# A change to a kernel

A Trainium2 kernel in Tile. Each change is traced through the code before it is run; then its result is given, and at the end why.

## The inputs

From the reference program:

~~~python
D_MODEL = 1024
BATCH = 1
SEQ = 256
DEPTH = 2
N_A_LAYERS = DEPTH // 2
N_B_LAYERS = DEPTH - N_A_LAYERS
D_FF = 2816
MOBA_HEADS = 16
MOBA_HEAD_DIM = D_MODEL // MOBA_HEADS
MOBA_BLOCK = 256
MOBA_TOPK = 3
MOBA_Q_CHUNK = 64
REL_BUCKETS = 32
REL_MAX_DIST = 128
MLA_HEADS = 16
MLA_Q_LORA = 384
MLA_KV_LORA = 256
MLA_NOPE = 64
MLA_ROPE = 32
MLA_V = 64
MLA_QK = MLA_NOPE + MLA_ROPE
ATTN_Q_BLOCK = 128
ROPE_BASE = 10000.0
EPS = 1e-6
NEG = -1e30
kernel_name = "yoco_moba_mla_macaron_adaln"
_drawn_inputs = setup_inputs
def setup_inputs(seed: int = 0) -> dict:
    key = jax.random.key(seed)
    ks = iter(jax.random.split(key, 32))
    D, F = D_MODEL, D_FF
    NA, NB = N_A_LAYERS, N_B_LAYERS
    def nrm(shape, fan_in, mult=1.0):
        return jax.random.normal(next(ks), shape, jnp.float32) * (mult * fan_in ** -0.5)
    def gain(shape):
        return 1.0 + 0.02 * jax.random.normal(next(ks), shape, jnp.float32)
    def small(shape, s=0.02):
        return s * jax.random.normal(next(ks), shape, jnp.float32)
    x = jax.random.normal(next(ks), (BATCH, SEQ, D), jnp.float32)
    c = jax.random.normal(next(ks), (BATCH, D), jnp.float32)
    offsets = jax.random.randint(next(ks), (BATCH,), 0, 1024, dtype=jnp.int32)
    positions = offsets[:, None] + jnp.arange(SEQ, dtype=jnp.int32)[None, :]
    return {
        "x": x,
        "c": c,
        "positions": positions,
        "ada_w": nrm((DEPTH, D, 9 * D), D, 0.5),
        "ada_b": small((DEPTH, 9 * D)),
        "norm_g": gain((DEPTH, 3, D)),
        "ffn_w_gate": nrm((DEPTH, 2, D, F), D),
        "ffn_w_up": nrm((DEPTH, 2, D, F), D),
        "ffn_w_down": nrm((DEPTH, 2, F, D), F),
        "rel_bias": small((REL_BUCKETS, MOBA_HEADS), 0.5),
        "moba_w_qkv": nrm((NA, D, 3 * MOBA_HEADS * MOBA_HEAD_DIM), D),
        "moba_q_g": gain((NA, MOBA_HEAD_DIM)),
        "moba_k_g": gain((NA, MOBA_HEAD_DIM)),
        "moba_w_o": nrm((NA, MOBA_HEADS * MOBA_HEAD_DIM, D), MOBA_HEADS * MOBA_HEAD_DIM),
        "kv_ada_w": nrm((D, 2 * D), D, 0.5),
        "kv_ada_b": small((2 * D,)),
        "kv_norm_g": gain((D,)),
        "w_dkv": nrm((D, MLA_KV_LORA + MLA_ROPE), D),
        "kv_a_norm_g": gain((MLA_KV_LORA,)),
        "w_uk": nrm((MLA_KV_LORA, MLA_HEADS * MLA_NOPE), MLA_KV_LORA),
        "w_uv": nrm((MLA_KV_LORA, MLA_HEADS * MLA_V), MLA_KV_LORA),
        "mla_k_g": gain((MLA_QK,)),
        "mla_w_dq": nrm((NB, D, MLA_Q_LORA), D),
        "mla_q_a_norm_g": gain((NB, MLA_Q_LORA)),
        "mla_w_uq": nrm((NB, MLA_Q_LORA, MLA_HEADS * MLA_QK), MLA_Q_LORA),
        "mla_q_g": gain((NB, MLA_QK)),
        "mla_w_o": nrm((NB, MLA_HEADS * MLA_V, D), MLA_HEADS * MLA_V),
    }
def setup_inputs(seed=0):
    import zlib
    import numpy as np
    out = dict(_drawn_inputs(seed))
    spreads = {}
    factors = {'ada_b': 2.707,
     'norm_g': 8.0,
     'moba_q_g': 8.0,
     'moba_k_g': 8.0,
     'kv_ada_b': 8.0,
     'kv_norm_g': 8.0,
     'kv_a_norm_g': 22.368,
     'mla_k_g': 23.12,
     'mla_q_a_norm_g': 8.0,
     'mla_q_g': 8.0}
    for name, (base, spread) in spreads.items():
        noise = np.random.default_rng([zlib.crc32(name.encode()), seed]).standard_normal(out[name].shape)
        drawn = base * np.exp(spread * noise) if base else spread * noise
        out[name] = __import__('jax').numpy.asarray(drawn.astype(out[name].dtype))
    for name, factor in factors.items():
        out[name] = (out[name] * factor).astype(out[name].dtype)
    return out
~~~

## The kernel

This version passes the check below. Parts that the changes do not touch are left out, as marked.

~~~python
import bisect
import heapq
import math
from contextlib import ExitStack, contextmanager
import concourse.bass as bass
import concourse.tile as tile
from concourse import mybir
from concourse.masks import make_identity
from concourse._compat import with_exitstack
F32 = mybir.dt.float32
F32R = mybir.dt.float32r
BF16 = mybir.dt.bfloat16
I32 = mybir.dt.int32
AF = mybir.ActivationFunctionType
ALU = mybir.AluOpType
AX = mybir.AxisListType
PSUM = bass.MemoryType.PSUM
DRAM = bass.MemoryType.DRAM
P = 128
D = 1024
KD = D // P
S = 256
NT = S // P
F = 2816
KF = F // P
FB = 512
MERGED = ((0, 0), (0, 1), (1, 0), (1, 1))
B1 = 6
FIRST_A = 1024
H = 16
DH = 64
GH = 4
NG = H // GH
QL = 384
KVL = 256
RO = 32
HR = RO // 2
QK = 96
EPS = 1e-6
NEG = -1e30
NB = 32
BUCKET_EDGES = [19, 21, 24, 27, 31, 35, 40, 46, 52, 59, 67, 77, 87, 99, 113]
ROPE_INV = [1.0, 0.5623413324356079, 0.3162277638912201, 0.17782793939113617,
# ... lines 44 to 50 left out
MAGIC = 12582912.0
LOOK = 1
LAG = 11
SIDE_TO = 6
ROPE_AT = 9
HOOKS = (3, 7)
CHAIN = 4.5
T_WAIT = 5.6
TQ_WAIT = 5.4
TK_WAIT = 4.6
S_WAIT = 2.4
PT_WAIT = 5.0
AV_WAIT = 2.6
LAT_WAIT = 5.0
G_WAIT = 2.6
BIAS_WAIT = 3.0
MOBA_PACE = 98.0
FFN_PACE = 172.0
NORMS = [(0, 0), (0, 1), (0, 2), (1, 0), (1, 1), (1, 2), "kv"]
NK = KD * len(NORMS)
def vectors():
    for layer in range(2):
        for sub in range(3):
            if (layer, sub) == (1, 1):
                yield "kv", 0
                yield "kv", 1
            for i in range(3):
                yield (layer, sub), i
# ... lines 79 to 114 left out
def lay_out(v):
    import numpy as np
    def tiled(w, kt):
        return w.reshape(kt, P, -1).transpose(1, 0, 2).reshape(-1)
    out = {"w": np.concatenate([
        tiled(np.concatenate([v[n][at][k0 * P:(k0 + kt) * P, c:c + cols] for n, at, c in parts], axis=1), kt)
        for parts, k0, kt, cols in weight_tiles()])}
# ... lines 122 to 124 left out
    mats, cols, rows = [], np.zeros((P, 3, NK), np.float32), []
# ... lines 126 to 135 left out
    gains = np.concatenate([v["norm_g"].reshape(6 * KD, P), v["kv_norm_g"].reshape(KD, P)])
# ... lines 137 to 139 left out
    more = [v["c"].reshape(KD, P).T, pos.view(np.float32).reshape(NT, P).T]
    for n in ("moba_q_g", "moba_k_g"):
        more.append(np.tile(v[n][0], 2)[:, None])
    for g in (v["mla_q_g"][0], v["mla_k_g"]):
        more += [np.concatenate([g[:DH], np.ones(P - DH, np.float32)])[:, None], np.tile(g[None, DH:], (P, 1))]
# ... lines 145 to 148 left out
    out["tab"] = np.concatenate([*[np.tile(x, (4, 1)) for x in (table[1:], table[:-1], end)], *keys], axis=1)
# ... lines 150 to 152 left out
def bcast_row(ap, n, parts=P):
    return bass.AP(tensor=ap.tensor, offset=ap.offset, ap=[[0, parts], [1, n]])
WAKE = 100.0
SWITCH = 95.0
COLD = 5600.0
TABLE = 1280.0
RATE = 330.0
FIRST_RATE = 405.0
FLIGHT = 8
HELD = 40e3
SOON = 600.0
MARGIN = 400.0
GATE_MARGIN = 3000.0
ROUND_OF_ORDER = 4
ENGINES = ("PE", "DVE", "Activation", "Pool", "SP")
def elements(ap):
    return math.prod(c for _, c in ap.ap[1:])
def duration(i, aps):
    kind, e = type(i).__name__, i.engine.name
    n = max([elements(x) for x in aps] or [0])
    if kind == "InstDMACopy":
        return (700.0 if e == "Pool" else 330.0), 0.0
    if e == "PE":
        if kind != "InstMatmult":
            return 12.0, 12.0
        cols, dt = elements(aps[-1]), i.ins[0].dtype
        if i.is_transpose:
            c = 109.0
        elif dt == F32R:
            c = max(256, cols) / 2.4 + 13.3
        elif dt == F32:
            c = 114.0 if aps[-1].ap[0][1] == DH else 2 * max(112.0, cols / 1.2 + 2.5)
        else:
            c = max(29.0, cols / 2.4 + 7.0)
        return c, c + 165.0
    psum = any(x.tensor.space == PSUM for x in aps)
    if e == "DVE":
        if kind == "InstTensorScalarPtr":
            full = len([x for x in aps if elements(x) == n]) > 2
            d = 205.0 + (1.05 if full else 0.54) * n if n > 8 else 155.0
            if aps[-1].tensor.dtype == mybir.dt.bfloat16 and n > 8:
                d = 267.0 + 0.42 * n
        elif kind == "InstTensorCopy":
# ... lines 196 to 198 left out
        else:
            d = 155.0 + 1.09 * n if kind in ("InstISA", "InstCustomDveAnt") else 150.0 + 1.045 * n
        return max(d - 83.0, 40.0), d
    if e == "Activation":
        d = (165.0 if psum else 195.0) + 0.845 * n + 95.0 * (len(aps) - 2) + 15.0 * (len(i.outs) > 1)
        return d - 110.0, d
    if e == "Pool":
# ... lines 206 to 211 left out
class Order:
    def __init__(self, nc, tc, rank, held, late, anchor):
        self.tc, self.rank, self.held = tc, rank, held
        self.tiles = {t.name: t for t in tc.info.tiles}
        self.ins, self.pre, self.aps = [], [], []
        self.uses, self.opened = {}, {}
        closed, seen, masks = [], {}, {}
        for i in nc.cur_bb.bb.instructions:
            kind = type(i).__name__
            if kind == "BassTilePoolBoundary":
                if i.op == "release":
                    closed.append(i.bass_pool_name)
                else:
                    self.opened[i.bass_pool_name] = list(closed)
            elif kind != "InstRegisterMove":
                self.add(i, seen, masks)
        n = len(self.ins)
        self.eng = [i.engine.name for i in self.ins]
        self.dma = [type(i).__name__ == "InstDMACopy" for i in self.ins]
        self.cost = [duration(i, a) for i, a in zip(self.ins, self.aps)]
        self.table = [{"Silu": "s", "Sin": "s", "Exp": "e"}.get(str(getattr(i, "func", "")).rsplit(".", 1)[-1])
                      if e == "Activation" else None for i, e in zip(self.ins, self.eng)]
        self.succ, self.after = [[] for _ in range(n)], [[] for _ in range(n)]
        self.npre = [len(p) for p in self.pre]
        for j, p in enumerate(self.pre):
            for i in p:
                self.succ[i].append(j)
        index = {i.name: k for k, i in enumerate(self.ins)}
# ... lines 240 to 264 left out
    def add(self, i, seen, masks):
        me, pre, aps = len(self.ins), set(), []
        for out, xs in ((False, i.ins), (True, i.outs)):
            for ap in [x.bass_ap for x in xs if getattr(x, "bass_ap", None) is not None]:
                aps.append(ap)
                t = self.tiles.get(ap.tensor.name)
                if t is None:
                    continue
                if t.space == DRAM:
                    p0, m = ap.offset, 1
                    p1 = p0 + sum(abs(s) * (c - 1) for s, c in ap.ap) + 1
                elif t.space == PSUM:
                    p0, p1, m = 0, P, 1
                else:
                    size = math.prod(ap.tensor.shape[1:])
                    p0 = ap.offset // size
                    p1 = p0 + ap.ap[0][1]
                    key = ap.offset % size, tuple(tuple(d) for d in ap.ap[1:])
                    if key not in masks:
                        m = 1 << key[0]
                        for step, count in reversed(key[1]):
                            one = m
                            for j in range(1, count if step else 1):
                                m |= one << (step * j)
                        masks[key] = m
                    m = masks[key]
                mine = seen.setdefault(t.name, [])
                for j, w, q0, q1, m2 in mine:
                    if (w or out or t.space == PSUM) and j != me and q0 < p1 and p0 < q1 and m & m2:
                        pre.add(j)
                if out:
                    mine[:] = [u for u in mine if not (p0 <= u[2] and u[3] <= p1 and u[4] | m == m)]
                mine.append((me, out, p0, p1, m))
                us = self.uses.setdefault(t.name, [])
                if us[-1:] != [me]:
                    us.append(me)
        self.ins.append(i)
        self.pre.append(pre)
        self.aps.append(aps)
    def transfer(self, k):
        a, o = self.aps[k][0], self.aps[k][-1]
        run = 4 * min(x.ap[-1][1] if x.ap[-1][0] == 1 else 1 for x in (a, o))
        eff = 1.0 if run >= 1024 else 0.93 if run >= 512 else 0.5 if run >= 128 else 0.03
        return 4 * elements(o) * o.ap[0][1] / (RATE * eff)
    def needs(self, pe_time):
        need = [1e12] * len(self.ins)
        for k in range(len(self.ins) - 1, -1, -1):
            then = [need[s] for s in self.succ[k]]
            then += [need[self.uses[self.next_tile[t]][0]] for t in self.tiles_of[k] if t in self.next_tile]
            d = min(then) - WAKE if then else 1e12
            d -= 2200.0 + self.transfer(k) if self.dma[k] else self.cost[k][1]
            if self.eng[k] == "PE" and not (type(self.ins[k]).__name__ == "InstMatmult" and self.ins[k].is_transpose):
                d = min(d, pe_time[k])
            need[k] = min([d] + [need[s] - 1.0 for s in self.after[k]])
# ... lines 319 to 327 left out
        at = dict.fromkeys(self.rings, 0)
# ... lines 329 to 347 left out
        def consider(k):
            r = ready[k]
            for t in self.tiles_of[k]:
                if t not in granted:
                    waiting.setdefault(t, []).append(k)
                    if t not in asked:
                        asked[t] = True
                        grant(self.ring[t])
                    return
                r = max(r, granted[t] + (WAKE if granted[t] else 0.0))
            r = ready[k] = max(r, self.held.get(self.ins[k].name, 0.0))
            heapq.heappush(known[self.eng[k]], (r, k))
# ... lines 360 to 466 left out
    def apply(self):
        info = mybir.DependencyInfo(mybir.DependencyClass.NoSync, mybir.DependencyReason.DATA)
        for ks in self.work_out()[1].values():
            for a, b in zip(ks, ks[1:]):
                self.tc.add_manual_dep(self.ins[b], self.ins[a].name, info, reason="order")
@with_exitstack
def trunk(ctx: ExitStack, tc: tile.TileContext, a: dict, out: bass.AP):
    nc = tc.nc
    cp = ctx.enter_context(tc.tile_pool(name="cp", bufs=1))
    rawp = ctx.enter_context(tc.tile_pool(name="rawp", bufs=3))
    splitp = ctx.enter_context(tc.tile_pool(name="splitp", bufs=8))
    adap = ctx.enter_context(tc.tile_pool(name="adap", bufs=3))
    modp = ctx.enter_context(tc.tile_pool(name="modp", bufs=2))
    hp = ctx.enter_context(tc.tile_pool(name="hp", bufs=1))
    tp = ctx.enter_context(tc.tile_pool(name="tp", bufs=2))
    sp = ctx.enter_context(tc.tile_pool(name="sp", bufs=8))
    dp = ctx.enter_context(tc.tile_pool(name="dp", bufs=1, space=DRAM))
    ps_mm = ctx.enter_context(tc.tile_pool(name="ps_mm", bufs=4, space=PSUM))
    ps_tr = ctx.enter_context(tc.tile_pool(name="ps_tr", bufs=3, space=PSUM))
    ps_ada = ctx.enter_context(tc.tile_pool(name="ps_ada", bufs=1, space=PSUM))
    uid = [0]
    def nm(s):
        uid[0] += 1
        return f"{s}_{uid[0]}"
# ... lines 491 to 494 left out
    def later(us, fn):
        uid[0] += 1
        bisect.insort(pend, (clock[0] + us, uid[0], fn))
    def run_next():
        assert pend
        was, busy[0] = busy[0], True
        pend.pop(0)[2]()
        busy[0] = was
    def until(cond):
        while not cond():
            run_next()
    def pe(us):
        clock[0] += us
        if busy[0]:
            return
        while pend and pend[0][0] <= clock[0]:
            run_next()
        while pace[0] and clock[0] >= pace[1]:
            pace[1] += pace[0]
            ada(1)
    def drain():
        while pend:
            run_next()
    first_rank, held, late, last_ffn = {}, {}, set(), []
    @contextmanager
    def noted(names):
        n = len(nc.cur_bb.bb.instructions)
        yield
        names.update(i.name for i in nc.cur_bb.bb.instructions[n:])
    @contextmanager
    def ranked(j):
        names = set()
        with noted(names):
            yield
        first_rank.update((n, j) for n in names)
    ident = cp.tile([P, P], F32, name="ident")
    make_identity(nc, ident)
    ones_r = cp.tile([P, P], F32R, name="ones_r")
    ones = ones_r.bitcast(F32)
    nc.vector.memset(ones, 1.0)
    ident_b = cp.tile([P, P], BF16, name="ident_b")
    nc.vector.tensor_copy(ident_b, ident)
    mhalf = cp.tile([P, 8], F32, name="mhalf")
    nc.vector.memset(mhalf, -0.5)
    xs = [cp.tile([P, D], F32, name=f"x{t}") for t in range(NT)]
    pos_f = a["positions"].rearrange("o s -> (o s)")
    all_cols = cp.tile([P, 3 * NK + KD + NT + 4 + 2 * RO], F32, name="cols")
# ... lines 542 to 546 left out
    cols, cact = all_cols[:, :3 * NK].rearrange("p (i c) -> p i c", i=3), places["c"]
    m_cols = cp.tile([P, 2, NK], F32, name="m_cols")
    c_b = cp.tile([P, D], F32, name="c_b")
    def split(src, n):
        hi = splitp.tile([P, n], F32R, tag="hi", name=nm("hi"))
        lo = splitp.tile([P, n], F32R, tag="lo", name=nm("lo"))
        nc.scalar.activation(hi, src, AF.Copy)
        nc.vector.tensor_tensor(lo, src, hi.bitcast(F32), op=ALU.subtract)
        return hi, lo
    def col_slice(i, key, k0=0, n=KD):
        c0 = NORMS.index(key) * KD + k0
        return (m_cols if i < 2 else cols)[:, i, c0:c0 + n]
    def column(key, i, k, wt):
        c = NORMS.index(key) * KD + k
        nc.vector.tensor_tensor_reduce(wt, wt, c_b, 1.0, cols[:, i, c:c + 1], op0=ALU.mult, op1=ALU.add,
                                       accum_out=m_cols[:, i, c:c + 1])
    def scale_col(key, k0=0, n=KD):
        s = col_slice(1, key, k0, n)
        nc.vector.scalar_tensor_tensor(s, s, 1.0, col_slice(2, key, k0, n), op0=ALU.add, op1=ALU.mult)
    mods = {}
    ready = set()
    def mod(*key):
        until(lambda: key in ready)
        return mods.get(key)
    def ada_tile(j, k):
        wt = adap.tile([P, D], F32, tag="adaw", name=nm("adaw"))
        nc.sync.dma_start(wt, a["ada"][j, k])
        return wt
    def ada_cols(j, key, i):
        for k in range(KD):
            column(key, i, k, ada_tile(j, k))
            if k < KD - 1:
                yield
        if i:
            scale_col(key)
        ready.add((key, ("sh", "sc")[i]))
        yield
    def ada_gate(j, key, row):
        for k in range(KD):
            with noted(late if key == (1, 2) else set()):
                if k == 0:
                    acc = adap.tile([P, D], F32, tag="acc", name=nm("acc"), bufs=1)
# ... lines 589 to 594 left out
        t = mods[key, "g"] = modp.tile([P, D], F32, tag="gate", name=nm("gate"))
        def sums():
            for hh in range(2):
                pt = ps_ada.tile([P, 512], F32, tag="ada", name=nm("adaps"))
                sl = slice(hh * 512, (hh + 1) * 512)
                nc.tensor.matmul(pt, ones_r, ahi[:, sl], start=True, stop=False)
                nc.tensor.matmul(pt, ones_r, alo[:, sl], start=False, stop=True)
                pe(0.44)
                nc.scalar.activation(t[:, sl], pt, AF.Copy, scale=1.0 if key[1] == 1 else 0.5)
            ready.add((key, "g"))
        later(3.0, sums)
        yield
    def ada_stream():
        row = 0
        for j, (key, i) in enumerate(vectors()):
            if i == 2:
                yield from ada_gate(j, key, row)
                row += 1
            elif key != (0, 0):
                yield from ada_cols(j, key, i)
    ada_it = ada_stream()
    ada_done = [0]
    def ada(n):
        for _ in range(n):
            if next(ada_it, "end") != "end":
                ada_done[0] += 1
    def ada_pace(vectors, us, wait=0.0):
        n = vectors * KD - ada_done[0]
        pace[0] = (us - wait) / n if n > 0 else None
        pace[1] = clock[0] + wait + (pace[0] or 0.0)
    def ada_until(vectors):
        pace[0] = None
        while ada_done[0] < vectors * KD:
            ada(1)
    wsrc = weight_tiles()
    wq, wpos = [], [0]
    def wload():
        parts, k0, kt, cols = next(wsrc)
        cols *= len(parts)
        raw = rawp.tile([P, kt * cols], F32, tag="raw", name=nm("raw"))
# ... lines 635 to 637 left out
        per = max(1, 1024 // cols)
# ... lines 639 to 646 left out
    def ahead(n):
        while len(wq) < n and n_tiles[0]:
            n_tiles[0] -= 1
            wq.append(wload())
    def nextw(look=LOOK):
        ahead(look + 1)
        return wq.pop(0)
    def mm3(ps, lh, ll, rh, rl, start, stop):
        nc.tensor.matmul(ps, lh, rh, start=start, stop=False)
        nc.tensor.matmul(ps, lh, rl, start=False, stop=False)
        nc.tensor.matmul(ps, ll, rh, start=False, stop=stop)
        pe(3 * max(256, rh.shape[-1]) * 0.422e-3)
    def mm_tile():
        return ps_mm.tile([P, 512], F32, tag="mm", name=nm("mm"))
    def tr_tile():
        return ps_tr.tile([P, 512], F32, tag="tr", name=nm("tr"))
    def at_tile():
        return ps_tr.tile([P, 512], F32, tag="tr", name=nm("at"))
    def split_evac(hi, lo, ps):
        nc.scalar.activation(hi, ps, AF.Copy)
        return nc.vector.tensor_tensor(lo, ps, hi.bitcast(F32), op=ALU.subtract)
    def small(shape, tag):
        return sp.tile(shape, F32, tag=tag, name=nm(tag))
    stats = {}
    def stat(t, hh, junk):
        x = xs[t][:, hh * 512:(hh + 1) * 512]
        s = small([P, 1], f"ssq{hh}")
        if hh == 0 or t:
            nc.scalar.activation(junk, x, AF.Square, scale=D ** -0.5, accum_out=s)
            nc.vector.tensor_scalar(s, s, stats[t] if hh else EPS, None, op0=ALU.add)
        else:
            nc.vector.tensor_tensor_reduce(junk, x, x, 1.0 / D, stats[t], op0=ALU.mult, op1=ALU.add, accum_out=s)
        stats[t] = s
    def rstd_of(t):
        r = small([P, 1], "rstd")
        nc.gpsimd.tensor_tensor(r, stats[t], mhalf[:, 0:1], op=ALU.pow)
        return r
    due = [0.0]
    def modulate_cols(t, r, keys, c0, n, wait):
        y = tp.tile([P, n], F32, tag="y", name=nm("y"), bufs=4)
        nc.scalar.activation(y, xs[t][:, c0:c0 + n], AF.Copy, scale=r)
        def fin():
            pt = tr_tile()[:, :n]
            for j in range(n // P):
                nc.tensor.transpose(kslice(pt, j), kslice(y, j), ident)
            pe(n // P * 0.11)
            for i, (key, h) in enumerate(keys):
                z = tp.tile([P, n], F32, tag="y", name=nm("z"), bufs=4) if i else y
                step = n if c0 or i else P
                for c in range(0, n, step):
                    modulate(pt[:, c:c + step], z[:, c:c + step], key, (c0 + c) // P, step,
                             on_vector=i > 0 or len(keys) > 1 and c0 >= 512)
                    split_h(h, c0 + c, step, z[:, c:c + step])
        due[0] = max(clock[0] + wait, due[0] + 0.01)
        later(due[0] - clock[0], fin)
    def modulate(xT, z, key, k0, n, on_vector=False):
        for j in range(n // P):
            shift, scale = [col_slice(i, key, k0 + j, 1) for i in range(2)]
            if on_vector:
                nc.vector.tensor_scalar(kslice(z, j), kslice(xT, j), scale, shift, op0=ALU.mult, op1=ALU.add)
            else:
                nc.scalar.activation(kslice(z, j), kslice(xT, j), AF.Identity,
                        scale=scale, bias=shift)
    def split_h(h, c0, n, z):
        ks = slice(c0 // P, (c0 + n) // P)
        h[2].update(range(ks.start, ks.stop))
        return split_evac(h[0][:, ks], h[1][:, ks], z.rearrange("p (k q) -> p k q", q=P))
    def modulate_T(t, keys, r, wait):
        for key, _ in keys:
            mod(key, "sc")
            mod(key, "sh")
        for c0 in range(0, D, 256):
            modulate_cols(t, r, keys, c0, 256, wait + c0 / 256)
    pair = []
    def new_h(t):
        if t == 0:
            pair[:] = [hp.tile([P, KD, 2, NT, P], F32R, tag="h", name=nm("h"))]
        return pair[0][:, :, 0, t], pair[0][:, :, 1, t], set(), pair[0]
    def hk(h, k):
        until(lambda: k in h[2])
        return h[0][:, k], h[1][:, k]
    def hk_both(h, k):
        for t in range(NT):
            until(lambda: k in h[t][2])
        both = h[0][3][:, k].rearrange("p i t q -> p (i t q)")
        return both[:, :S], both[:, S:], both
    def norm_T(t, key, *more):
        h = new_h(t)
        modulate_T(t, [(key, h), *more], rstd_of(t), CHAIN)
        return h
    def resid(t, half, ps, gate, last=False):
        cs = slice(half * 512, (half + 1) * 512)
        y = tp.tile([P, 512], F32, tag="ry", name=nm("ry"), bufs=1)
        nc.vector.tensor_tensor(y, ps, gate[:, cs], op=ALU.mult)
        nc.vector.tensor_tensor(xs[t][:, cs], xs[t][:, cs], y, op=ALU.add)
        if last:
            nc.sync.dma_start(out[0, t * P:(t + 1) * P, cs], xs[t][:, cs])
        else:
            stat(t, half, y)
    def kslice(tile_, k):
        return tile_[:, k * P:(k + 1) * P]
    def ffn(layer, idx, h, after, ada_to, start=None):
        last = (layer, idx) == (1, 1)
        with ExitStack() as st:
            gp = st.enter_context(tc.tile_pool(name=nm("gp"), bufs=1))
            gT = {}
            gq = gp
            def units(f, gate, up=None):
                g = gp.tile([P, S], F32, tag="gT", name=nm("g"), bufs=2)
# ... lines 756 to 758 left out
                else:
                    u = gp.tile([P, S], F32, tag="uT", name=nm("u"), bufs=1 if start else 2)
# ... lines 761 to 766 left out
                gh, gl = [gq.tile([P, S], F32R, tag=f"{nme}{f}", name=nm(nme)) for nme in ("gh", "gl")]
# ... lines 768 to 775 left out
            for t in range(0 if start else NT):
# ... lines 777 to 786 left out
                g = gp.tile([P, FB], F32, tag="g", name=nm("g"), bufs=2)
                nc.scalar.activation(g, acc[0], AF.Silu)
                nc.vector.tensor_tensor(g, acc[1], g, op=ALU.mult)
                def fin(t=t, g=g):
                    pt = tr_tile()
                    for j in range(FB // P):
                        nc.tensor.transpose(kslice(pt, j), kslice(g, j), ident)
                    pe(FB // P * 0.11)
                    gh, gl = [gp.tile([P, FB], F32R, tag=f"{nme}_{t}", name=nm(nme)) for nme in ("gh", "gl")]
                    split_evac(gh, gl, pt)
                    for j in range(FB // P):
                        gT[j, t] = (kslice(gh, j), kslice(gl, j))
                later(G_WAIT, fin)
            for f0 in range(B1 * P if start else FB, F, S):
                if f0 == SIDE_TO * S:
                    while start and next(side[0], "end") != "end":
                        bias_step()
                    gq = st.enter_context(tc.tile_pool(name=nm("gp"), bufs=1))
# ... lines 805 to 830 left out
            for half in range(2):
                acc = [mm_tile() for _ in range(NT)]
                wl = []
                def mms(t, k):
                    until(lambda: (k, t) in gT)
                    mm3(acc[t], *gT[k, t], *wl[k], start=k == 0, stop=k == KF - 1)
                lag = LAG if half == 1 else 0
                for k in range(KF):
                    if len(wl) <= k:
# ... lines 840 to 843 left out
                gate = mod((layer, 2 * idx), "g")
                resid(0, half, acc[0], gate, last)
                if half == 1:
                    ada_until(ada_to)
                    after(0)
                    for k in range(KF - lag, KF):
                        mms(1, k)
                resid(1, half, acc[1], gate, last)
            after(1)
    UNITS = [(0, [0, 1, 2, 3]), (1, [0, 1]), (1, [2, 3])]
    def attention(ap, g, qTs, kTs, vs, bias, oT, state, after_s=None):
        pT, ss, sms = {}, [], []
        def scores():
            until(lambda: state.get("av", 0) >= g)
            banks = []
            for t, es in UNITS:
                nk = P * (t + 1)
                ps = at_tile()
                ps3 = ps.rearrange("p (e k) -> p e k", k=nk)
                if bias is None:
                    nc.tensor.matmul(ps, ident_b, masks[t], start=True, stop=False)
                for i, e in enumerate(es):
                    nc.tensor.matmul(ps3[:, i, :], qTs(e, t), kTs(e, nk), start=bias is not None,
                                     stop=bias is not None or i == len(es) - 1)
                banks.append(ps3)
            pe(3.0)
            mxs = []
            for (t, es), ps3 in zip(UNITS, banks):
                nk = P * (t + 1)
                s3 = ap.tile([P, 512], F32, tag="w", name=nm("s"), bufs=5).rearrange("p (e k) -> p e k", k=nk)
                mx = small([P, 4], "mx")
                if bias is None:
                    nc.vector.tensor_reduce(mx[:, :len(es)], ps3, axis=AX.X, op=ALU.max, negate=True)
                else:
                    for i, e in enumerate(es):
                        s2, ps2 = [x[:, i, :].rearrange("p (b c k) -> p b c k", c=P // NB, k=NB) for x in (s3, ps3)]
                        nc.vector.tensor_tensor_reduce(s2, ps2, bias(t, e), 1.0, 3.0e38,
                                                       op0=ALU.add, op1=ALU.min, accum_out=mx[:, i:i + 1])
                ss.append(s3)
                mxs.append(mx)
            for u, (t, es) in enumerate(UNITS):
                sm = small([P, 4], "sm")
                for i in range(len(es)):
                    nc.scalar.activation(ss[u][:, i, :], (banks if bias is None else ss)[u][:, i, :], AF.Exp,
                                         bias=mxs[u][:, i:i + 1], scale=1.0 if bias is None else -1.0,
                                         accum_out=sm[:, i:i + 1])
                rs = small([P, 4], "rs")
                n = len(es)
                nc.vector.reciprocal(rs[:, :n], sm[:, :n])
                nc.vector.tensor_tensor(ss[u], ss[u], rs[:, :n, None].to_broadcast([P, n, P * (t + 1)]), op=ALU.mult)
            state["s"] = g + 1
            later(PT_WAIT, transposes)
        def transposes():
            for u, (t, es) in enumerate(UNITS):
# ... lines 898 to 901 left out
                w = ap.tile([P, 512], F32, tag="w", name=nm("pT"), bufs=5)
# ... lines 903 to 930 left out
        for half in range(2):
            for t in range(NT):
                acc[t, half] = mm_tile()
        for t, half, k0 in ((0, 0, 0), (0, 1, 0), (1, 0, 0), (0, 0, 4), (0, 1, 4), (1, 1, 0), (1, 0, 4), (1, 1, 4)):
# ... lines 935 to 942 left out
    def head_rstd(ap, src, n, d, extra=None):
        sq = ap.tile([P, 512], F32, tag="sq", name=nm("sq"), bufs=1)[:, :n]
        nc.scalar.activation(sq, src, AF.Square, scale=d ** -0.5)
        nh = n // (d if extra is None else DH)
        v, v2, r = [small([P, 2 * GH], g)[:, :nh] for g in ("hv", "hv2", "hr")]
        nc.vector.tensor_reduce(v, sq.rearrange("p (h d) -> p h d", h=nh), axis=AX.X, op=ALU.add)
        nc.vector.tensor_scalar(v2, v, EPS if extra is None else extra, None, op0=ALU.add)
        nc.gpsimd.tensor_tensor(r, v2, mhalf[:, :nh], op=ALU.pow)
        return r
    bias_d = dp.tile([3, P // NB, P, H * NB], F32, name="bias_d")
    groups = []
    def bias_steps():
        V = nc.vector
        with ExitStack() as st:
            bp = st.enter_context(tc.tile_pool(name="bp", bufs=1))
            posi = bp.tile([P, S], I32, name="posi")
            nc.sync.dma_start(posi, bcast_row(pos_f, S))
            btab = bp.tile([P, 3 * H + NT * NB], F32, name="btab")
# ... lines 961 to 964 left out
            low = bp.tile([P, NB], F32, name="low")
# ... lines 966 to 968 left out
            own = bp.tile([P, NB], F32, name="own")
            key = bp.tile([P, NT, NB], F32, name="key")
            least = bp.tile([P, 1], F32, name="least")
            posq = bp.tile([P, S], F32, name="posq")
# ... lines 973 to 977 left out
            below = bp.tile([P, NT, NB], F32, name="below")
            V.tensor_scalar(below, key, -1.0, 0.5, op0=ALU.mult, op1=ALU.add)
            yield
            pieces = [[bp.tile([P, 4, H], BF16, name=f"tab{i}{j}") for j in range(3)] for i in range(2)]
            def parts():
                blk = bp.tile([P, 4], F32, name="blk")
                V.tensor_reduce(blk, ident.rearrange("p (j b) -> p j b", b=NB), axis=AX.X, op=ALU.add)
                V.tensor_tensor(tab, prev, tab, op=ALU.subtract)
                for signs in range(2):
                    rows = bp.tile([P, 4, H], F32, tag="rows", name=nm("rows"))
# ... lines 988 to 996 left out
            def mms(kb, t, c, oh):
                pt = tr_tile()
                for i in range(8):
                    for pi in range(3):
                        nc.tensor.matmul(pt[:, i * 64:(i + 1) * 64],
                             oh[:, i, (t - kb) * P:(t - kb + 1) * P], pieces[i % 2][pi], start=pi == 0, stop=pi == 2)
                pe(0.65)
                bt = bp.tile([P, H, NB], F32, tag="bt", name=nm("bt"), bufs=3)
                nc.scalar.activation(bt, pt.rearrange("p (m h) -> p h m", h=H), AF.Copy)
                if t == kb:
                    nc.gpsimd.affine_select(bt, bt, pattern=[[0, H], [-1, NB]], compare_op=ALU.is_ge, fill=-NEG,
                                            base=-NB * c, channel_multiplier=1)
                nc.sync.dma_start(bias_d[t + kb, c], bt.rearrange("p h k -> p (h k)"))
            for kb in range(NT):
                n = P * (NT - kb)
                for c in range(4):
                    oh = bp.tile([P, 8, n], BF16, tag="oh", name=nm("oh"), bufs=3)
# ... lines 1014 to 1027 left out
    def hold(fn, until=None):
        names = set()
        with noted(names):
            fn()
        held.update((n, until or HELD) for n in names)
    def bias_step():
        if len(groups) < 2:
            hold(lambda: next(side[0], None))
        if groups:
            later(BIAS_WAIT, groups.pop(0))
    side = [bias_steps()]
    def moba(h, after):
        with ExitStack() as st:
            ap = st.enter_context(tc.tile_pool(name="moba", bufs=1))
            bg = {}
            def load_bias(g):
                bg[g] = ap.tile([P, 3, P // NB, GH * NB], F32, tag="bg", name=nm("bg"))
                cs = slice(g * GH * NB, (g + 1) * GH * NB)
                nc.gpsimd.dma_start(bg[g], bias_d[:, :, :, cs].rearrange("u c p f -> p u c f"))
            load_bias(0)
            gains = {n: places[n] for n in ("moba_q", "moba_k")}
            hold(lambda: nc.vector.tensor_scalar(gains["moba_q"], gains["moba_q"], -DH ** -0.5, None, op0=ALU.mult), 130e3)
            qz = ap.tile([P, 2, GH // 2, S], F32, name="qz")
            nc.gpsimd.memset(qz[DH:, 0], 0.0)
            nc.gpsimd.memset(qz[:DH, 1], 0.0)
            oTp = ap.tile([P, KD, 2, NT, P], F32R, name="oT")
            oT = [(oTp[:, :, 0, t], oTp[:, :, 1, t], set(), oTp) for t in range(NT)]
            state, parts, qn, v = {}, {}, {}, {}
            def wt(nme, k):
                pl = parts.setdefault(nme, [])
                if len(pl) <= k:
                    pl += nextw()
                return pl[k]
            def project(nme, t, look=None):
                ps = mm_tile()
                for k in range(KD):
                    w = wt(nme, k)
                    mm3(ps, *hk(h[t], k), *w, start=k == 0, stop=k == KD - 1)
                    if look and k == KD // 2 - 1:
                        ahead(look)
                return ps
            def qk(g, t, look=None):
                ps = project(g, t, look)
                r = head_rstd(ap, ps, 2 * GH * DH, DH)
                x = qn[g, t] = ap.tile([P, 2 * GH * DH], F32, tag="qn", name=nm("qn"), bufs=2)
                nc.vector.tensor_tensor(x.rearrange("p (h d) -> p h d", d=DH), ps.rearrange("p (h d) -> p h d", d=DH),
                                        r[:, :, None].to_broadcast([P, 2 * GH, DH]), op=ALU.mult)
                if t:
                    later(T_WAIT, lambda: to_T(g))
            def vals(g, t, look=None):
                ps = project(("v", g), t, look)
                if t == 0:
                    v[g] = v[g + 1] = ap.tile([P, NT, 512], F32, tag="v", name=nm("v"), bufs=2)
                nc.scalar.activation(v[g][:, t, :], ps, AF.Copy)
                if t:
                    state["v"] = g + 2
            def to_T(g):
                until(lambda: state.get("s", 0) >= g)
                kT = ap.tile([P, GH // 2, S], F32, tag="kT", name=nm("kT"))
                for i in range(2):
                    pt = tr_tile()
                    for t in range(NT):
                        for j in range(GH // 2):
                            nc.tensor.transpose(kslice(pt, 2 * j + t), kslice(qn[g, t], 2 * i + j), ident)
                    pv = pt.rearrange("p (j q) -> p j q", j=GH // 2)
                    if i:
                        nc.scalar.activation(kT, pv, AF.Copy, scale=gains["moba_k"])
                        continue
                    for o in range(2):
                        hd = slice(o * DH, (o + 1) * DH)
                        nc.scalar.activation(qz[hd, o], pv[hd], AF.Copy, scale=gains["moba_q"][hd])
                pe(0.9)
                attention(
                    ap, g,
                    lambda e, t: qz[:, e % 2, e // 2, t * P:(t + 1) * P],
                    lambda e, n: kT[:, e // 2, :n],
                    lambda e, kb: v[g][:, kb, (g % 2 * GH + e) * DH:(g % 2 * GH + e + 1) * DH],
                    lambda t, e: bg[g][:, t:2 * t + 1, :, e * NB:(e + 1) * NB],
                    oT, state, lambda: g + 1 < NG and load_bias(g + 1))
            for t in range(NT):
                qk(0, t)
# ... lines 1109 to 1114 left out
    def rope_tables():
        posf = cp.tile([P, NT], F32, name="posf")
        nc.vector.tensor_copy(posf, places["pos"].bitcast(I32))
        inv = cp.tile([P, HR], F32, name="inv")
        for i, vv in enumerate(ROPE_INV):
            nc.gpsimd.memset(inv[:, i:i + 1], vv)
        ang = cp.tile([P, NT, HR], F32, name="ang")
        for t in range(NT):
            nc.vector.tensor_scalar(ang[:, t, :], inv, posf[:, t:t + 1], None, op0=ALU.mult)
        kk = cp.tile([P, NT, HR], F32, name="kk")
# ... lines 1125 to 1130 left out
        for nme, off in (("sin", 0.0), ("cos", math.pi / 2)):
            t_ = cp.tile([P, NT, HR], F32, name="rt_" + nme)
            w_ = cp.tile([P, NT, HR], F32, name="rw_" + nme)
# ... lines 1134 to 1143 left out
    masks = [cp.tile([P, 4 * P], BF16, name=f"mask{t}") for t in range(NT)]
    def mla_consts():
        def cone(shape, name):
            return cp.tile(shape, F32, name=name)
# ... lines 1148 to 1166 left out
    def rope_apply(ap, dst, src, shape, CG, SG):
        n = math.prod(shape[1:])
        m1, m2 = [ap.tile([P, 256], F32, tag=g, name=nm(g), bufs=1)[:, :n] for g in ("m1", "m2")]
        if len(shape) == 4:
            m1, m2 = [m.rearrange("p (t h d) -> p t h d", t=shape[1], h=shape[2]) for m in (m1, m2)]
        nc.vector.tensor_tensor(m1, src, CG, op=ALU.mult)
        nc.vector.tensor_tensor(m2, src, SG, op=ALU.mult)
        nc.vector.tensor_tensor(dst[..., :HR], m1[..., :HR], m2[..., HR:], op=ALU.subtract)
        nc.vector.tensor_tensor(dst[..., HR:], m1[..., HR:], m2[..., :HR], op=ALU.add)
    def lat_norm_T(ap, src, n, gain, lat, t):
        y = ap.tile([P, 512], F32, tag="w", name=nm("ly"), bufs=5)[:, :n]
        s = small([P, 1], "ssq0")
        nc.scalar.activation(y, src, AF.Square, scale=n ** -0.5, accum_out=s)
# ... lines 1180 to 1184 left out
        def fin():
            pt = tr_tile()
            for j in range(n // P):
                nc.tensor.transpose(kslice(pt, j), kslice(y, j), ident)
            pe(0.11 * n // P)
            pv = pt[:, :n].rearrange("p (k q) -> p k q", q=P)
            split_evac(lat[0][:, :, t * P:(t + 1) * P], lat[1][:, :, t * P:(t + 1) * P], pv)
            lat[2].add(t)
        later(LAT_WAIT, fin)
    def mla(h, hs, after):
        with ExitStack() as st:
            ap = st.enter_context(tc.tile_pool(name="mla", bufs=2))
            def one(shape, name, dt=F32):
                return ap.tile(shape, dt, name=name, bufs=1)
            ga_kv = ap.tile([P, 2 * QL], F32, tag="qn", name="ga_kv", bufs=1)[:, :KVL]
            nc.scalar.dma_start(ga_kv, bcast_row(a["kv_a_norm_g"], KVL))
            ga_q = ap.tile([P, 2 * QL], F32, tag="kn", name="ga_q", bufs=1)[:, :QL]
# ... lines 1202 to 1205 left out
            NV = KVL + RO
            pls = [[], []]
            for t in range(NT):
                for i, (src, n) in ((1, (h, QL)), (0, (hs, NV))):
# ... lines 1210 to 1220 left out
                    junk = ap.tile([P, 256], F32, tag="m1", name=nm("kj"), bufs=1)[:, :RO]
# ... lines 1222 to 1229 left out
            state = {}
            def proj(t, src, pl_, nk, n):
                until(lambda: t in src[2])
                ps = mm_tile()
                for k in range(nk):
                    mm3(ps[:, :n], src[0][:, k, t * P:(t + 1) * P],
                        src[1][:, k, t * P:(t + 1) * P], *pl_[k],
                        start=k == 0, stop=k == nk - 1)
                return ps[:, :n]
            def heads(ps):
                return ps.rearrange("p (h d) -> p h d", h=GH)
            def to_T(g, kind, nat, gcol, then):
                dst = ap.tile([QK, GH, S], F32, tag=kind + "T", name=nm(kind + "T"))
                for t in range(NT):
                    pt = tr_tile()
                    for e in range(GH):
                        nc.tensor.transpose(pt[:QK, e * P:(e + 1) * P], nat[:, t, e, :], ident)
                    nc.scalar.activation(dst[:, :, t * P:(t + 1) * P],
                                         pt[:QK, :].rearrange("p (e q) -> p e q", q=P), AF.Copy, scale=gcol)
                pe(0.9)
                state["T" + kind] = g + 1
                then[kind] = dst
                if len(then) == 2:
                    qT, kT = then["q"], then["k"]
                    attention(ap, g, lambda e, t: qT[:, e, t * P:(t + 1) * P], lambda e, n: kT[:, e, :n],
                              lambda e, kb: vs[g][:, kb, e * DH:(e + 1) * DH], None, oT, state)
            vs = {}
            for g in range(NG):
                then = {}
                pq = nextw()
                qn = ap.tile([P, NT, GH, QK], F32, tag="qn", name=nm("qn"), bufs=1)
# ... lines 1261 to 1270 left out
                kn = ap.tile([P, NT, GH, QK], F32, tag="kn", name=nm("kn"), bufs=1)
                until(lambda: state.get("av", 0) >= g - 1)
                v = vs[g] = ap.tile([P, NT, GH * DH], F32, tag="v", name=nm("v"))
# ... lines 1274 to 1285 left out
    def first(units):
        key = (0, 0)
        n1 = 2 * B1 * P
        with ExitStack() as st:
            fp = st.enter_context(tc.tile_pool(name="fp", bufs=1))
            zeros = fp.tile([P, P], BF16, name="zeros")
            nc.vector.memset(zeros, 0.0)
            c8 = fp.tile([P, P], F32, name="c8")
            for p in (32, 64):
                nc.vector.memset(c8[p:2 * p], 0.0)
            wt = [[splitp.tile([P, D], F32, tag=g, name=nm("adaw")) for g in ("hi", "lo")] for _ in range(KD)]
            cuts = (0, FIRST_A, n1)
            raws = [rawp.tile([P, 2048], F32, tag="raw", name=nm("raw")) for _ in range(3)]
            raws += [adap.tile([P, D], F32, tag="adaw", name=nm("raw")) for _ in range(3)]
# ... lines 1300 to 1302 left out
            def load_w(k):
                for w, c, e in zip(place[k], cuts, cuts[1:]):
                    src = a["first"][k, c * P:e * P].rearrange("(p f) -> p f", p=P)
                    step = 512 if k == 0 else e - c
                    for c1 in range(0, e - c, step):
                        nc.sync.dma_start(w[:, c1:c1 + step], src[:, c1:c1 + step])
# ... lines 1309 to 1330 left out
            ps_x = [tr_tile(), ps_ada.tile([P, 512], F32, tag="ada", name=nm("tr"))]
# ... lines 1332 to 1336 left out
            for t in range(NT):
                with ranked(1):
# ... lines 1339 to 1342 left out
                    diag.append(fp.tile([P, P], F32, name=nm("diag")))
# ... lines 1344 to 1348 left out
            def transposed(k):
                xT = ps_x[k % 2][:, :S]
                with ranked(2 * k + 1):
                    for t in range(NT):
# ... lines 1353 to 1355 left out
                        if k % 2 == 0:
                            y[t] = tp.tile([P, 256], F32, tag="y", name=nm("y"), bufs=4)
# ... lines 1358 to 1363 left out
            for k in range(KD):
                with ranked(2 * k + 2):
# ... lines 1366 to 1368 left out
                    z = tp.tile([P, S], F32, tag="y", name=nm("z"), bufs=4)
# ... lines 1370 to 1374 left out
                with ranked(2 * k + 3):
                    hi, lo = [fp.tile([P, n1], F32R, tag=g, name=nm(g), bufs=2) for g in ("whi", "wlo")]
# ... lines 1377 to 1399 left out
    def norm_to(key):
        def after(t):
            hnext[t] = norm_T(t, key)
        return after
# ... lines 1404 to 1409 left out
    def q_norm(t):
        parts = [adap.tile([P, D], F32R, tag="acc" if t and g else "adaw", name=nm("hkv"), bufs=1 if t and g else 3)
                 for g in range(2)]
        hkv[t] = *[x.rearrange("p (k q) -> p k q", q=P) for x in parts], set()
        hnext[t] = norm_T(t, (1, 1), ("kv", hkv[t]))
# ... lines 1415 to 1419 left out
def kernel(**inputs):
# ... lines 1421 to 1424 left out
    arrays, aps = {}, {}
    for name, v in lay_out(inputs).items():
        v = np.ascontiguousarray(v)
        arrays[f"in_{name}_dram"] = v
        aps[name] = nc.dram_tensor(f"in_{name}_dram", v.shape, mybir.dt.from_np(v.dtype),
                                   kind="ExternalInput").ap()
    out = nc.dram_tensor("out_0_dram", (1, S, D), F32, kind="ExternalOutput").ap()
# ... lines 1432 to 1436 left out
~~~

## The check

Each version is built for the chip and then run in the instruction-level simulator with its race detector on. The run must end, and the outputs must be finite and agree with the reference within bounds. A version can fail by a data race, a semaphore race, a deadlock, NaN or inf, wrong values, a read of memory that it has not written, or a refusal by the build. The simulator fills memory that was never written with NaN and refuses most reads of bytes that still belong to an earlier tile. Tile gives a tile its slot at its first write; tiles of one tag take their slots in the order in which the code first writes them, while other ready work may be reordered; a deadlock over slots is found when the kernel is built.

## Change 1, to the kernel above

~~~diff
--- before.py
+++ after.py
@@ -181,7 +181,9 @@
         elif dt == F32R:
             c = max(256, cols) / 2.4 + 13.3
         elif dt == F32:
-            c = 114.0 if aps[-1].ap[0][1] == DH else 2 * max(112.0, cols / 1.2 + 2.5)
+            c = 2 * max(112.0, cols / 1.2 + 2.5)
+            if DH in (aps[-1].ap[0][1], aps[0].ap[0][1]):
+                c /= 2
         else:
             c = max(29.0, cols / 2.4 + 7.0)
         return c, c + 165.0
@@ -214,7 +216,7 @@
         self.tc, self.rank, self.held = tc, rank, held
         self.tiles = {t.name: t for t in tc.info.tiles}
         self.ins, self.pre, self.aps = [], [], []
-        self.uses, self.opened = {}, {}
+        self.uses, self.opened, self.halves = {}, {}, 0
         closed, seen, masks = [], {}, {}
         for i in nc.cur_bb.bb.instructions:
             kind = type(i).__name__
@@ -298,6 +300,11 @@
                 us = self.uses.setdefault(t.name, [])
                 if us[-1:] != [me]:
                     us.append(me)
+        if i.engine.name == "PE":
+            half = type(i).__name__ == "InstMatmult" and aps[0].ap[0][1] == DH
+            if half and self.halves:
+                pre.add(self.halves)
+            self.halves = me if half else 0
         self.ins.append(i)
         self.pre.append(pre)
         self.aps.append(aps)
@@ -850,9 +857,10 @@
                         mms(1, k)
                 resid(1, half, acc[1], gate, last)
             after(1)
-    UNITS = [(0, [0, 1, 2, 3]), (1, [0, 1]), (1, [2, 3])]
     def attention(ap, g, qTs, kTs, vs, bias, oT, state, after_s=None):
         pT, ss, sms = {}, [], []
+        halves = bias is not None
+        UNITS = [(0, [0, 1, 2, 3]), (1, [0, 2] if halves else [0, 1]), (1, [1, 3] if halves else [2, 3])]
         def scores():
             until(lambda: state.get("av", 0) >= g)
             banks = []
@@ -860,13 +868,20 @@
                 nk = P * (t + 1)
                 ps = at_tile()
                 ps3 = ps.rearrange("p (e k) -> p e k", k=nk)
-                if bias is None:
-                    nc.tensor.matmul(ps, ident_b, masks[t], start=True, stop=False)
+                if halves:
+                    odd = mm_tile()[:, :2 * P].rearrange("p (e k) -> p e k", k=P) if t == 0 else None
+                    banks.append([(odd if odd is not None and e % 2 else ps3)[:, e // 2, :] for e in es])
+                    continue
+                banks.append(ps3)
+                nc.tensor.matmul(ps, ident_b, masks[t], start=True, stop=False)
                 for i, e in enumerate(es):
-                    nc.tensor.matmul(ps3[:, i, :], qTs(e, t), kTs(e, nk), start=bias is not None,
-                                     stop=bias is not None or i == len(es) - 1)
-                banks.append(ps3)
-            pe(3.0)
+                    nc.tensor.matmul(ps3[:, i, :], qTs(e, t), kTs(e, nk), start=False, stop=i == len(es) - 1)
+            for t in range(NT if halves else 0):
+                for e in range(GH):
+                    u = 1 + e % 2 if t else 0
+                    nc.tensor.matmul(banks[u][UNITS[u][1].index(e)], qTs(e, t), kTs(e, P * (t + 1)),
+                                     start=True, stop=True)
+            pe(1.5 if halves else 3.0)
             mxs = []
             for (t, es), ps3 in zip(UNITS, banks):
                 nk = P * (t + 1)
@@ -876,7 +891,7 @@
                     nc.vector.tensor_reduce(mx[:, :len(es)], ps3, axis=AX.X, op=ALU.max, negate=True)
                 else:
                     for i, e in enumerate(es):
-                        s2, ps2 = [x[:, i, :].rearrange("p (b c k) -> p b c k", c=P // NB, k=NB) for x in (s3, ps3)]
+                        s2, ps2 = [x.rearrange("p (b c k) -> p b c k", c=P // NB, k=NB) for x in (s3[:, i, :], ps3[i])]
                         nc.vector.tensor_tensor_reduce(s2, ps2, bias(t, e), 1.0, 3.0e38,
                                                        op0=ALU.add, op1=ALU.min, accum_out=mx[:, i:i + 1])
                 ss.append(s3)
@@ -1047,9 +1062,6 @@
             load_bias(0)
             gains = {n: places[n] for n in ("moba_q", "moba_k")}
             hold(lambda: nc.vector.tensor_scalar(gains["moba_q"], gains["moba_q"], -DH ** -0.5, None, op0=ALU.mult), 130e3)
-            qz = ap.tile([P, 2, GH // 2, S], F32, name="qz")
-            nc.gpsimd.memset(qz[DH:, 0], 0.0)
-            nc.gpsimd.memset(qz[:DH, 1], 0.0)
             oTp = ap.tile([P, KD, 2, NT, P], F32R, name="oT")
             oT = [(oTp[:, :, 0, t], oTp[:, :, 1, t], set(), oTp) for t in range(NT)]
             state, parts, qn, v = {}, {}, {}, {}
@@ -1081,26 +1093,23 @@
                 nc.scalar.activation(v[g][:, t, :], ps, AF.Copy)
                 if t:
                     state["v"] = g + 2
+            def rows(e):
+                return slice(e % 2 * DH, (e % 2 + 1) * DH)
             def to_T(g):
                 until(lambda: state.get("s", 0) >= g)
-                kT = ap.tile([P, GH // 2, S], F32, tag="kT", name=nm("kT"))
+                qT, kT = [ap.tile([P, GH // 2, S], F32, tag=x, name=nm(x)) for x in ("qT", "kT")]
                 for i in range(2):
                     pt = tr_tile()
                     for t in range(NT):
                         for j in range(GH // 2):
                             nc.tensor.transpose(kslice(pt, 2 * j + t), kslice(qn[g, t], 2 * i + j), ident)
                     pv = pt.rearrange("p (j q) -> p j q", j=GH // 2)
-                    if i:
-                        nc.scalar.activation(kT, pv, AF.Copy, scale=gains["moba_k"])
-                        continue
-                    for o in range(2):
-                        hd = slice(o * DH, (o + 1) * DH)
-                        nc.scalar.activation(qz[hd, o], pv[hd], AF.Copy, scale=gains["moba_q"][hd])
+                    nc.scalar.activation(kT if i else qT, pv, AF.Copy, scale=gains["moba_k" if i else "moba_q"])
                 pe(0.9)
                 attention(
                     ap, g,
-                    lambda e, t: qz[:, e % 2, e // 2, t * P:(t + 1) * P],
-                    lambda e, n: kT[:, e // 2, :n],
+                    lambda e, t: qT[rows(e), e // 2, t * P:(t + 1) * P],
+                    lambda e, n: kT[rows(e), e // 2, :n],
                     lambda e, kb: v[g][:, kb, (g % 2 * GH + e) * DH:(g % 2 * GH + e + 1) * DH],
                     lambda t, e: bg[g][:, t:2 * t + 1, :, e * NB:(e + 1) * NB],
                     oT, state, lambda: g + 1 < NG and load_bias(g + 1))
~~~

### Trace

1. Hunks in order.
 - `duration`: the F32 matmul cost is halved when `DH` is the partition count of `aps[0]` or `aps[-1]`.
 - `Order.__init__`: a field `self.halves`, set to 0.
 - `Order.add`: an extra predecessor between adjacent 64-row matmuls on PE.
 - `UNITS` becomes local to `attention`; with a bias, the t=1 units are heads [0, 2] and [1, 3].
 - `scores`: the bias path uses an extra `mm` bank `odd` for odd heads at t=0. The matmuls move to a second loop, and `pe` gets 1.5.
 - The DVE reduce takes `ps3[i]` from a list.
 - `moba`: `qz` and its two memsets go.
 - `to_T`: `qT` and `kT`, both [128, 2, 256] F32, and head operands that are 64-partition slices.

2. `duration`. The list `aps` is filled from `i.ins`, then `i.outs`, so `aps[0]` is a matmul input and `aps[-1]` the output. For a 64-column, 64-partition output the cost becomes 2·112/2 = 112 where it was 114. This number only feeds the ordering, whose result is emitted as NoSync edges beside Tile's own dependencies. No data is at stake.

3. `self.halves`. It is set to 0 in `__init__` ahead of the loop that calls `self.add(i, seen, masks)`, so it exists in time. In one moba `scores` there are eight 64-row matmuls, traced below. The first finds `self.halves` 0 unless a half matmul directly preceded it; the second adds the first's index, and so to the eighth. A following full-row PE instruction stores 0. Could this form a cycle? Every added edge goes from a lower index to a higher one, as do those from `seen`, and `pre` is a set built before `npre` counts it. The new edges follow code order, which is also the order of first writes. Nothing circular arises from them alone.

4. Indices in `scores`, bias path.
 - Unit 0 (t=0, es 0..3): nk=128, `ps3` is [128, 4, 128], `odd` is `mm_tile()[:, :256]` as [128, 2, 128]. The entries are e0→A[0], e1→odd[0], e2→A[1], e3→odd[1].
 - Unit 1: nk=256, `ps3` is [128, 2, 256], heads 0, 2 → B[0], B[1].
 - Unit 2: heads 1, 3 → C[0], C[1], with `odd` None, so the conditional picks `ps3`.
 - The loop: t=0 uses `banks[0][e]`. At t=1, e=0 gives u=1 index 0; e=1 gives u=2 index 0; e=2 gives u=1 index 1; e=3 gives u=2 index 1.

 All eight regions are written once, in the order A, odd, A, odd, B, C, B, C.

5. Do two row tiles write one bank? The Trainium skill's PSUM page warns that different row tiles may not access one bank at the same time, and that nothing in the hardware arbitrates. Even heads read partitions 0..63, odd heads 64..127. Banks A and B receive only even heads, `odd` and C only odd heads. Any tile that takes such a bank later waits for the DVE reads of the earlier tile to end. The regrouping [0, 2], [1, 3] and the separate `odd` bank are what closes this.

6. Accumulate bits. Each matmul has `start=True, stop=True`, so the second in bank A clears the bank's bits but not data, as the skill's PSUM page says. A[0] is already complete and nothing accumulates onto it. Its values survive. For `bias is None` the sequence is still the mask matmul with `start=True, stop=False`, then heads with `start=False`, `stop` on the last. The group is the former one.

7. Head mapping. `kslice(qn[g, t], 2 * i + j)` with i=0, j=0 covers heads 0 and 1 of q; after the transpose head 0 lies on partitions 0..63 and head 1 on 64..127. `kslice(pt, 2 * j + t)` and the view "(j q)" give column t·128 within j. Head 3 reads `rows(3)` = 64..127, `e // 2` = 1: correct. K with i=1 has the same layout, so both matmul operands start at the same partition, 0 or 64, as the tile position requires. The old zeros in `qz` only cancelled the other head, so a 64-row contraction gives the same sum.

8. Gains. `moba_q` is `np.tile(..., 2)[:, None]`, a full 128-row column. One activation with `scale=gains["moba_q"]` applies row d's gain to both halves, as the two sliced ones did. The multiply by `-DH ** -0.5` happens once at the top of `moba`, before `to_T` in code, and Tile orders the read after it.

9. Reuse of `qT`. The pool `ap` has `bufs=1`. `to_T(g)` starts with `until(lambda: state.get("s", 0) >= g)`, so the matmuls reading the group g−1 tiles have already been emitted, and the first ACT write of the new `qT` waits for them. The same line guarded `kT` before. Both tiles are written over all 128 partitions and 512 columns before the matmuls, so no unwritten byte is read. Space falls: 4096 bytes for `qz` become 2048 per partition.

10. Does `odd` exhaust the four `mm` slots? A printed `project` holds one bank until its reads, emitted straight after. The tight place is the output projection: order (0,0,0), (0,1,0), (1,0,0), then (0,0,4), with `acc` tiles taking slots at first write. If a late group's `scores` is emitted while k 4..7 are awaited, three accumulators are live and one slot is free. `odd` takes it, and its last use, the DVE reduce, is emitted inside the same `scores`. The fourth accumulator, (1,1,0), is first written only after (0,0,4) and (0,1,4) have consumed all groups. The `acc[1,1]` tile() call may precede that of `odd`, but slots go by first write. Four at most; no cycle in the printed lines. The omitted part of the projection and `grant` are not visible.

11. The `tr` tag still has A, B, C against three buffers. Tile A's last reader, the reduce of unit 0, is emitted after C's first write, so up to three can be live at once, and three exist. The transposes of `to_T` are finished users by then.

12. DVE reduce. `s3[:, i, :]` and `ps3[i]` are both [128, nk], split as (b, 4, 32) with b = t+1; `bias(t, e)` gives `t:2*t+1`, that is 1 or 2 blocks, with head e's columns. Position i in `s3` holds head `es[i]`. One PSUM input and one SBUF input per instruction is legal. The Exp path reads `ss[u]` with a bias and `banks[u]`, still a tile view, without.

13. Consumers of `UNITS`. `transposes` iterates `for u, (t, es) in enumerate(UNITS)` and is a closure over the new local list. Its inner lines, 898–901 and 903–930, are left out, so how they turn a position into a head cannot be read; old unit 2, heads [2, 3], already made position differ from head. No printed line uses `UNITS` or `qz` elsewhere.

14. Weighing. No fault survives. The riskiest new access is the interleaved 64-row matmul pair from two row tiles; `(odd if odd is not None and e % 2 else ps3)` and the unit regrouping keep each bank to one row tile. Residual risk sits in the omitted `transposes` body and slot code. The forecast is that the version passes.

Verdict before the run: it passes the check (chance of passing: 83 in 100).

### Result

The version passed the check. It also gave the right result on a Trainium2 chip.

## Why change 1 passed

A near version failed with a data race:

~~~text
PsumBankConflict: PSUM bank conflict (core 0): PE WRITE(at_522_3049) and the earlier PE WRITE(at_522_3049) both use PSUM bank 5, partitions 0-31, and nothing orders them: the earlier instruction is PE instruction #1849 and engine PE is only synchronized with PE instructions through #1835. PSUM collision: two Tensor Engine matmuls from different row tiles (stationary operands at SBUF partitions 0 and 64, tiling mode 64x128) write the same PSUM bank quadrant (partitions 0-127 and 0-127) without ordering. The PE array runs different row tiles of one tiling mode concurrently; on trn2 this is NRT error 1004 (PSUM_COLLISION) at 4 or more fp32 columns per matmul and silently wrong sums at 1-2 colum [cut]
~~~

From that version to this one:

~~~diff
--- before.py
+++ after.py
@@ -869,13 +869,17 @@
                 ps = at_tile()
                 ps3 = ps.rearrange("p (e k) -> p e k", k=nk)
+                if halves:
+                    odd = mm_tile()[:, :2 * P].rearrange("p (e k) -> p e k", k=P) if t == 0 else None
+                    banks.append([(odd if odd is not None and e % 2 else ps3)[:, e // 2, :] for e in es])
+                    continue
                 banks.append(ps3)
-                if halves:
-                    continue
                 nc.tensor.matmul(ps, ident_b, masks[t], start=True, stop=False)
                 for i, e in enumerate(es):
                     nc.tensor.matmul(ps3[:, i, :], qTs(e, t), kTs(e, nk), start=False, stop=i == len(es) - 1)
-            for u, e in ((0, 0), (2, 1), (0, 2), (2, 3), (1, 0), (0, 1), (1, 2), (0, 3)) if halves else ():
-                t, es = UNITS[u]
-                nc.tensor.matmul(banks[u][:, es.index(e), :], qTs(e, t), kTs(e, P * (t + 1)), start=True, stop=True)
+            for t in range(NT if halves else 0):
+                for e in range(GH):
+                    u = 1 + e % 2 if t else 0
+                    nc.tensor.matmul(banks[u][UNITS[u][1].index(e)], qTs(e, t), kTs(e, P * (t + 1)),
+                                     start=True, stop=True)
             pe(1.5 if halves else 3.0)
             mxs = []
@@ -888,5 +892,5 @@
                 else:
                     for i, e in enumerate(es):
-                        s2, ps2 = [x[:, i, :].rearrange("p (b c k) -> p b c k", c=P // NB, k=NB) for x in (s3, ps3)]
+                        s2, ps2 = [x.rearrange("p (b c k) -> p b c k", c=P // NB, k=NB) for x in (s3[:, i, :], ps3[i])]
                         nc.vector.tensor_tensor_reduce(s2, ps2, bias(t, e), 1.0, 3.0e38,
                                                        op0=ALU.add, op1=ALU.min, accum_out=mx[:, i:i + 1])
~~~

The place most likely to break is the causal unit at t=0, where all four heads share one unit. Even heads contract over SBUF partitions 0 to 63 and odd heads over 64 to 127, so their matmuls use different row tiles. In the near version unit 0 had a single bank, and its list `(0, 0), (2, 1), (0, 2), (2, 3), (1, 0), (0, 1), (1, 2), (0, 3)` wrote heads 0, 2, 1, 3 into it. The message reports two writes of `at_522_3049` in bank 5 from row tiles at partitions 0 and 64, unordered; likely unit 0's even and odd heads, since the other units hold one parity each.

The passing line `odd = mm_tile()[:, :2 * P]` with `(odd if odd is not None and e % 2 else ps3)` gives odd heads their own bank. Units [0, 2] and [1, 3] do the same at t=1.

The rule stands in the message and on the Trainium skill's PSUM page: different row tiles may not access one bank at the same time, and software must order them. The Trainium skill's TensorE page says matmuls start and complete in program order; the message does not accept that as ordering here. The `self.halves` edges add only a NoSync order, so they cannot replace the bank split.

The trace in hindsight. Step 5 decided it: it asked whether two row tiles meet in one bank and closed that with the `odd` bank and the regrouping; the `odd` bank is what separates the near version. Recounted: the bank order in step 4, the 4096 to 2048 bytes in step 9, the three `tr` banks in step 11 and the 1 or 2 bias blocks in step 12 all agree. Step 10 rested partly on the omitted projection body and `grant`, step 13 on the omitted body of `transposes`. The pass settles both doubts for the check: the build found no slot deadlock, and the head mapping gave right values. The chip run also gave the right result.

To carry over. When a full-row matmul is split into 64-row matmuls on two row tiles, list for every PSUM bank which row tiles write it, unit by unit, and do not count issue order as separating them.
